# A change to a kernel

A Trainium2 kernel in raw Bass. Each change is traced through the code before it is run; then its result is given, and at the end why.

## The inputs

From the reference program:

~~~python
D_MODEL = 1024
BATCH = 1
SEQ = 512
DEPTH = 1
DEC_BATCH = 1
DEC_SEQ = 32
PAST_LEN = 256
CHUNK = 64
EPS = 1e-6
MLA_HEADS = 8
Q_LORA = 256
KV_LORA = 128
NOPE_DIM = 64
ROPE_DIM = 32
V_DIM = 64
ROPE_THETA = 10000.0
QBLK = 128
GLA_HEADS = 4
GLA_DK = 128
GLA_DV = 256
GATE_RANK = 16
GATE_TEMP = 16.0
GLA_BLOCK = 16
N_GROUPS = 4
EXPERTS_PER_GROUP = 8
N_EXPERTS = 32
TOP_K = 2
EXPERT_FF = 512
ROUTE_BLOCK = 128
IN_SPLITS = (Q_LORA, KV_LORA, ROPE_DIM, GLA_HEADS * GLA_DK, GLA_HEADS * GLA_DK, GLA_HEADS * GLA_DV, GATE_RANK, GLA_HEADS * GLA_DV, D_MODEL, D_MODEL)
IN_COLS = Q_LORA + KV_LORA + ROPE_DIM + 2 * GLA_HEADS * GLA_DK + 2 * GLA_HEADS * GLA_DV + GATE_RANK + 2 * D_MODEL
kernel_name = "streaming_mla_gla_hier_moe"
~~~

## The kernel

This version passes the check below. Parts that the changes do not touch are left out, as marked.

~~~python
from contextlib import ExitStack
import numpy as np
import concourse.bass as bass
from concourse import mybir
ALU = mybir.AluOpType
ACT = mybir.ActivationFunctionType
AX = mybir.AxisListType
F32 = mybir.dt.float32
F32R = mybir.dt.float32r
BF16 = mybir.dt.bfloat16
U32 = mybir.dt.uint32
I32 = mybir.dt.int32
P = 128
D = 1024
SEQ, DEC, PAST = 512, 32, 256
TOK = SEQ + DEC
HALF = TOK // 2
NT = 5
# ... lines 19 to 21 left out
HEADS, Q_LORA, KV_LORA, NOPE, ROPE, VD = 8, 256, 128, 64, 32, 64
QK = NOPE + ROPE
ATT_SCALE = float(1.0 / np.sqrt(QK))
GH, DK, DV, RANK = 4, 128, 256, 16
# ... lines 26 to 30 left out
NBLK = NE + NOVER
PAIRS = NE // 2
NSETS = 3
# ... lines 34 to 44 left out
CONST_AT = {}
# ... lines 46 to 52 left out
def shape_constants():
    c = np.zeros((P, NCONST), np.float32)
    def put(name, a):
        at, n = CONST_AT[name]
# ... lines 57 to 72 left out
    put("base", np.arange(NE) * float(SLOTS))
    put("steps", np.arange(1, 9) * float(SLOTS))
# ... lines 75 to 80 left out
    put("blk_start", np.arange(1, NBLK) * float(SLOTS))
    put("tok_p", (r[:, None] + 1) * valid)
    put("tok_i", np.arange(NT) * float(P) * valid)
    put("half", (r[:, None] >= SLOTS) - 4.0)
    return c
EARLY_GR = 4
# ... lines 87 to 101 stand in the diff
WT = weight_tiles()
# ... lines 103 to 123 stand in the diff
LAST_OUT = {}
for _o, (_k, _j, _w) in enumerate(OUT):
    if _w is not None:
# ... lines 127 to 133 stand in the diff
    return DEC, SEQ, SEQ, PAST + DEC
def split_columns(n):
    return 4 * P if WT[n][0] == "wa" else D
class Steps:
    def __init__(self, eng, sem):
        self.eng, self.sem, self.n = eng, sem, 0
# ... lines 140 to 144 left out
def hT_high(nc, act, i, hTf_ready, hT_hi, hT_f, hT_hi_ready):
    act.wait_ge(hTf_ready, i + 1)
    nc.scalar.copy(hT_hi[:, :, i * P:i * P + ROWS[i]], hT_f[i][:, :, 0:ROWS[i]]).then_inc(hT_hi_ready, 1)
# ... lines 148 to 162 left out
def _build(nc, t, ctx):
    def sem(name):
        return ctx.enter_context(nc.semaphore(name))
    def flat(name):
        return t[name].rearrange("a b c -> (a b) c")
    BASE = 16512
    class Region:
        def __init__(self, at):
            self.at = at
        def __call__(self, name, shape, dt=F32, after=None):
            n = 1
            for s in shape[1:]:
                n *= s
            size = n * mybir.dt.size(dt)
            h = nc.alloc_sbuf_tensor_at(name, shape, dt, offset=self.at)
            self.at += (size + 31) // 32 * 32
            return h
    R = Region(BASE)
    X = R("x_rows", [P, NT, D])
    cst = R("cst", [P, NCONST])
    mean256 = R("mean256", [P, P])
    mean128 = R("mean128", [P, P])
    ones = R("ones", [P, P])
    eps_col = R("eps_col", [P, 1])
    qlow = R("qlow", [1, P], BF16)
    khigh = R("khigh", [1, P], BF16)
    g_mix = R("g_mix", [P, KD])
    g_q = R("g_q", [P, 2])
    g_kv = R("g_kv", [P, 1])
# ... lines 192 to 197 stand in the diff
    w_g2 = R("w_g2", [RANK + 1, GH * DK])
    st_x = R("st_x", [P, 6, NT])
    meta = R("meta", [1, NOVER + 1], I32)
    G1 = R("gather_at", [P, NBLK])
    S1 = R("scatter_at", [P, NBLK])
    gidx = R("gidx", [P, 1], U32)
    sidx = [R(f"sidx{n}", [P, 1], U32) for n in range(2)]
    gate = R("gate", [P, 2, NT])
    RING = R.at
    raw = [R(f"raw{n}", [P, D]) for n in range(NRAW)]
    whi = [R(f"whi{n}", [P, D], F32R) for n in range(NHIGH)]
    wlo = [R(f"wlo{n}", [P, D], F32R) for n in range(NSPLIT)]
    HT = R.at
    hT_hi = R("hT_hi", [P, KD, TOK], F32R)
    hT_lo = R("hT_lo", [P, KD, TOK], F32R)
    ARENA = R.at
    LAST = 229344
    A = Region(ARENA)
    oa_hi = A("oa_hi", [P, 4, TOK], F32R)
    oa_lo = A("oa_lo", [P, 4, TOK], F32R)
    glr = A("glr", [RANK + 1, TOK])
    AFTER_OA = A.at
    w_kv = A("w_kv", [P, D])
    ckvA = A("ckvA", [P, KEYS])
    kpeA = A("kpeA", [P, KEYS])
    VALUES = A.at
    V = A("V", [P, 7, HEADS * VD])
# ... lines 225 to 234 stand in the diff
    kr = A("kr", [P, TOK])
# ... lines 236 to 241 stand in the diff
    cqs = Q_("cqs", [P, 2, TOK])
    rq = Q_("rq", [P, TOK])
    S_ = Region(SM)
# ... lines 245 to 284 stand in the diff
    E_ = Region(YT)
# ... lines 286 to 292 stand in the diff
    K_ = Region(RING)
    xsb = K_("xsb", [P, D])
# ... lines 295 to 298 left out
    W_ = Region(K_.at)
    parts = [W_(f"we{n}", [P, 4096]) for n in range(3 * NSETS)]
    we = [parts[1:4], parts[4:7], [parts[0], parts[7], parts[8]]]
    PART = 16384
    assert K_.at + PART >= HT and K_.at + 6 * PART <= YT and K_.at + 7 * PART <= MG and W_.at >= F_.at
    RT = W_.at
    M_ = Region(RING + 4096)
# ... lines 306 to 313 left out
    vacant = M_("vacant", [P, NBLK])
    assert M_.at <= K_.at
    Z_ = Region(K_.at + PART)
    zc = [Z_(f"zc{n}", [P, 2, D]) for n in range(NT)]
    zo = [Z_(f"zo{n}", [P, D]) for n in range(NT)]
    def con(name, rows=P):
        at, n = CONST_AT[name]
        return cst[0:rows, at:at + n]
    proj = ctx.enter_context(nc.psum_tensor("proj", [P, 2, 2, 512], F32))
    bank = ctx.enter_context(nc.psum_tensor("bank", [P, 4, 512], F32))
    rows = nc.dram_tensor("token_rows", (TOK, D), F32, kind="Internal").ap()
    ys = nc.dram_tensor("expert_out", (4 * TOK, FF), F32, kind="Internal").ap()
# ... lines 326 to 334 left out
    proj_read = [sem(f"proj_read{n}") for n in range(2)]
# ... lines 336 to 354 left out
    proj_done = sem("proj_done")
# ... lines 356 to 360 left out
    q_ready = sem("q_ready")
    cache_T = sem("cache_T")
# ... lines 363 to 392 left out
    S_ready = sem("S_ready")
    S_stored = sem("S_stored")
    osq_ready = sem("osq_ready")
# ... lines 396 to 399 left out
    mg_ready = sem("mg_ready")
# ... lines 401 to 446 left out
    y_ready = sem("y_ready")
    y_last = sem("y_last")
# ... lines 449 to 454 stand in the diff
    consts_set = sem("consts_set")
    act_seq, dve_seq = sem("act_seq"), sem("dve_seq")
    def chunk_views(L, c):
# ... lines 458 to 460 left out
        def part(at, n):
            return ex[:, at:at + n]
        late = exq[c % 2]
        return (part(0, n0).rearrange("p (h s l) -> p h s l", h=GH, s=ns),
                part(n0, n1).rearrange("p (h s l) -> p h s l", h=GH, s=ns),
                part(n0 + n1, n1).rearrange("p (h l) -> p h l", h=GH),
                late[:, 0:n1].rearrange("p (h l) -> p h l", h=GH),
                late[:, GH * P:GH * P + GH].rearrange("p (h l) -> p h l", h=GH))
    T_ = Region(RT)
# ... lines 470 to 492 left out
    def _(sp):
        def weight_source(n):
            kind, j = WT[n]
            dst = raw[n % NRAW]
# ... lines 497 to 514 left out
        def load_weights(n):
            if n >= NRAW:
                sp.wait_ge(w_split, n - NRAW + 1)
            for dst, src in weight_source(n):
                sp.dma_start(dst, src).then_inc(w_loaded[n % NRAW], 16)
# ... lines 520 to 531 left out
        for part in range(2):
            sp.dma_start(w_kv[:, part * FF:(part + 1) * FF].rearrange("p (h c) -> p h c", c=NOPE),
                         w_ukv.rearrange("p (h t c) -> p t h c", t=2, c=NOPE)[:, part]).then_inc(kv_loaded, 16)
        sp.dma_start(caches[:, 0, :, :], t["cache_ckv"].rearrange("a b (c p) d -> p (a b c) d", p=P)).then_inc(caches_loaded, 16)
# ... lines 536 to 549 stand in the diff
                sp.dma_start(t["krope_prompt"].rearrange("a b (c p) d -> p (a b c) d", p=P), kbuf[:, 0:4, :]).then_inc(lat_stored, 16)
# ... lines 551 to 564 stand in the diff
            src = w[e:e + 1] if isinstance(e, int) else w[bass.ds(e, 1)]
            sp.dma_start(we[s][part][:, :], src.rearrange("o p n -> (o p) n")).then_inc(we_loaded[s][part], 16)
        sp.wait_ge(proj_done, OUT_INDEX["wb", 7] + 1)
# ... lines 568 to 573 stand in the diff
            sp.wait_ge(h2_ready, i + 1)
            sp.dma_start(rows[i * P:i * P + ROWS[i], :], h2[0:ROWS[i], i, :]).then_inc(rows_stored, 16)
# ... lines 576 to 596 left out
        with sp.If(n_more > 0):
            with sp.Fori(0, NOVER) as b:
                with sp.If(b < n_more):
                    e = sp.value_load(meta[0:1, bass.ds(b, 1)], min_val=0, max_val=NE - 1)
                    sp.wait_ge(more_free, b + 1)
                    for part in range(3):
                        w = (w_eg, w_eu, w_ed)[part]
                        sp.dma_start(we[0][part][:, :], w[bass.ds(e, 1)].rearrange("o p n -> (o p) n")).then_inc(more_w, 16)
# ... lines 605 to 609 left out
        for i in range(NT):
# ... lines 611 to 614 left out
            dst = flat("y_prompt")[i * P:(i + 1) * P, :] if i < 4 else flat("y_sample")
            sp.dma_start(dst, zo[i][0:ROWS[i], :]).then_inc(y_stored, 16)
        sp.wait_ge(y_stored, 16 * NT)
        sp.wait_ge(S_stored, 32)
        sp.wait_ge(lat_stored, 64)
    @block.gpsimd
    def _(pool):
        def split(n):
            c = split_columns(n)
            pool.wait_ge(w_high, n + 1)
            if n >= NSPLIT:
                pool.wait_ge(proj_done, LAST_OUT[n - NSPLIT] + 1)
# ... lines 627 to 632 left out
        def low_output(h):
            two = slice(2 * h, 2 * h + 2)
            pool.wait_ge(ob_high, h + 1)
            nc.gpsimd.tensor_tensor(ob_lo[:, two, :], gqk[:, two, :], ob_hi[:, two, :].bitcast(F32),
                                    ALU.subtract).then_inc(ob_ready, 1)
        def gate_output(h):
# ... lines 639 to 646 stand in the diff
                gate_output(h)
            for h in low_outputs_after.get(WT[n], ()):
# ... lines 649 to 662 left out
        for c in range(2):
            nc.gpsimd.tensor_tensor(q_i[:, c * NT:(c + 1) * NT, :], is_blk[:, c * NT:(c + 1) * NT, :],
                                    con("tok_i").unsqueeze(2).to_broadcast([P, NT, NBLK]), ALU.mult)
# ... lines 666 to 691 left out
                    pool.wait_ge(more_stored, b * 16 + 16)
                    pool.sem_inc(more_free, 1)
# ... lines 694 to 699 stand in the diff
            nc.gpsimd.tensor_tensor(zo[i][0:r, :], zo[i][0:r, :], g_fin[0:r, :], ALU.mult).then_inc(y_ready, 1)
    @block.tensor
    def _(pe):
        ident = con("ident")
        emitted = [0]
        def take(kind, j):
            o = emitted[0]
            assert OUT[o][:2] == (kind, j), (OUT[o], kind, j)
            emitted[0] += 1
            if o >= 2:
                pe.wait_ge(proj_read[o % 2], o // 2)
            return o, o % 2
        def add_x(slot, j):
            for i in range(NT):
                r = ROWS[i]
                for half in range(2):
                    a, b = max(i * P, half * HALF), min(i * P + r, (half + 1) * HALF)
                    if a < b:
# ... lines 718 to 731 stand in the diff
                    pe.wait_ge(ob_ready, k // 2 + 1)
                at = (k * 4 + j % 4) * P if kind == "uq" else k * P
                for half in range(2):
                    mm = pe.matmul(proj[:, slot, half, 0:HALF], w[:, at:at + P], r[:, k, half * HALF:(half + 1) * HALF],
# ... lines 736 to 742 stand in the diff
            pe.wait_ge(xn_ready, i + 1)
            if i >= 2:
                pe.wait_ge(hTf_ready, i - 1)
            for k in range(KD):
                at = (k % 4) * P
                mm = pe.transpose(bank[:, 2 * (i % 2) + k // 4, at:at + r], xn[i % 2][0:r, k * P:(k + 1) * P], ident[0:r, 0:r])
            mm.then_inc(xT_ready, 1)
        pe.wait_ge(hT_ready, NT)
        product("cq", 0)
        product("cq", 1)
        product("kv", 0)
        product("kr", 0)
        product("gr", 0)
        pe.wait_ge(consts_set, 1)
        pe.wait_ge(hTf_ready, NT)
        pe.wait_ge(proj_read[1], OUT_INDEX["cq", 1] // 2 + 1)
        pe.wait_ge(proj_read[0], OUT_INDEX["cq", 0] // 2 + 1)
# ... lines 760 to 764 left out
        pe.wait_ge(proj_read[0], OUT_INDEX["kv", 0] // 2 + 1)
# ... lines 766 to 774 left out
        mm.then_inc(cache_T, 1)
# ... lines 776 to 783 left out
        pe.transpose(bank[0:DEC, 2, 256:256 + ROPE], kpeA[64:96, SEQ + PAST:KEYS], ident[64:96, 64:96]).then_inc(out_T, 1)
# ... lines 785 to 790 left out
        for b in range(7):
            o, slot = take("V", b)
            r = P if b < 6 else DEC
            pe.matmul(proj[0:r, slot, 0, :], ckvA[:, b * P:b * P + r], w_kv[:, FF:2 * FF], start=True, stop=True)\
                .then_inc(proj_done, 1)
        def keys(hp):
            o, slot = take("K", hp)
            for half in range(2):
                mm = pe.matmul(proj[:, slot, half, 0:KEYS // 2], w_kv[:, hp * P:(hp + 1) * P],
                               ckvA[:, half * (KEYS // 2):(half + 1) * (KEYS // 2)], start=True, stop=True)
            mm.then_inc(proj_done, 1)
        def scores(u):
            hp, i, a = UNITS[u]
            h = 2 * hp + a
            r, q0, k0, n = unit_shape(i)
            if i == 0 and a == 0:
                ko = OUT_INDEX["K", hp]
                pe.wait_ge(proj_read[ko % 2], ko // 2 + 1)
                pe.wait_ge(q_ready, h + 2)
# ... lines 810 to 821 left out
        def turn_probs(u):
            hp, i, a = UNITS[u]
# ... lines 824 to 830 left out
        def pv(u):
            hp, i, a = UNITS[u]
            h = 2 * hp + a
# ... lines 834 to 839 left out
            for b, kr_, vb in blocks:
                mm = pe.matmul(bank[64 * a:64 * a + 64, 3, 0:r],
                               V[0:kr_, vb, h * VD:(h + 1) * VD], probT[u % 2][0:kr_, b * r:(b + 1) * r],
                               start=(b == 0), stop=(b == len(blocks) - 1))
            mm.then_inc(pv_done, 1)
        keys(0)
        keys(1)
        NU = len(UNITS)
# ... lines 848 to 864 stand in the diff
            if c == 4:
                pe.wait_ge(gate_abs, 1)
# ... lines 867 to 871 left out
        def decays(c):
# ... lines 873 to 877 left out
            for h in range(GH):
                mm = pe.matmul(bank[:, cum_bank(c), h * P:h * P + L], la[0:L, c, h * DK:(h + 1) * DK], con("tri16")[0:L, 0:L],
                               start=True, stop=True)
            mm.then_inc(cum_done, 1)
        def turn_values(j):
            o = OUT_INDEX["gv", j]
            pe.wait_ge(proj_read[o % 2], o // 2 + 1)
# ... lines 885 to 900 left out
        for c in range(NT):
# ... lines 902 to 918 left out
            if c >= 1:
                pe.wait_ge(attT_copied, c)
# ... lines 921 to 928 stand in the diff
            if c == 4:
                pe.wait_ge(state_loaded, 16)
                state = S_smp
            elif c:
                pe.wait_ge(S_ready, c)
                state = S_st
            for n in range(8):
                h = n // 2
                out = proj[:, slot, n // 4, (n % 4) * P:(n % 4) * P + L]
# ... lines 938 to 940 left out
            mm.then_inc(proj_done, 1)
            o, slot = take("st", c)
            pe.wait_ge(kdT_copied, c + 1)
            for h in range(GH):
                mm = pe.matmul(proj[:, slot, h // 2, (h % 2) * DV:(h % 2 + 1) * DV], kdT[0:L, h, :],
                               vtok[0:L, c, h * DV:(h + 1) * DV], start=True, stop=True)
            mm.then_inc(proj_done, 1)
        def o_mean(h):
            o, slot = take("om", h)
            pe.wait_ge(osq_ready, h + 1)
            for half in range(2):
                for j in range(2):
# ... lines 953 to 971 stand in the diff
            pe.wait_ge(x_loaded[i], 32)
        pe.wait_ge(w_rt_ready, 1)
# ... lines 974 to 980 left out
        for j in range(8):
            product("wo", j)
# ... lines 983 to 985 left out
        def x2_rows(i):
# ... lines 987 to 991 left out
            else:
                _, slot = take("x2", i)
# ... lines 994 to 1013 left out
        at = bank[:, 3, 0:NBLK]
# ... lines 1015 to 1020 left out
        pe.wait_ge(proj_read[0], len([o for o in range(len(OUT)) if o % 2 == 0]))
        pe.wait_ge(proj_read[1], len([o for o in range(len(OUT)) if o % 2 == 1]))
# ... lines 1023 to 1042 left out
        def pair(it, m):
# ... lines 1044 to 1048 left out
            for s in range(2):
                u = 2 * m + s
                w = we[u % NSETS]
                for part in range(2):
                    pe.wait_ge(we_loaded[u % NSETS][part], it * 32 + 16 * (u // NSETS) + 16)
# ... lines 1054 to 1082 left out
    def _(act):
        step = Steps(act, act_seq)
        need = [0] * NRAW
        def high(n):
# ... lines 1087 to 1089 left out
            nc.scalar.copy(whi[n % NHIGH][:, 0:c], raw[n % NRAW][:, 0:c]).then_inc(w_high, 1)
        def out_of(kind, j):
            o = OUT_INDEX[kind, j]
            act.wait_ge(proj_done, o + 1)
            w = OUT[o][2]
            if w is not None and LAST_OUT[w] == o and w + NHIGH < len(WT):
                high(w + NHIGH)
            return o, proj[:, o % 2, :, 0:HALF]
        def halves(ap):
            return ap.rearrange("p (a b) -> p a b", a=2)
        def root_mean_square(junk, src, out, done):
            step(nc.scalar.activation(junk, src, ACT.Square, accum_out=out))
            step.settle()
            nc.scalar.activation(out, out, ACT.Sqrt, scale=1.0 / D, bias=eps_col[0:out.shape[0], :]).then_inc(done, 1)
# ... lines 1104 to 1116 left out
        def output_gate(j):
            o, ps = out_of("gr", j)
            nc.scalar.activation(halves(grs[:, j, :]), ps, ACT.Silu).then_inc(proj_read[o % 2], 1)
        for j in range(2):
            o, ps = out_of("cq", j)
            nc.scalar.copy(halves(cq[:, j, :]), ps)
            nc.scalar.activation(halves(cqs[:, j, :]), ps, ACT.Square).then_inc(proj_read[o % 2], 1)
        o, ps = out_of("kv", 0)
        nc.scalar.copy(halves(kvr[:, :]), ps)
        nc.scalar.activation(halves(kvs[:, :]), ps, ACT.Square).then_inc(proj_read[o % 2], 1)
        o, ps = out_of("kr", 0)
        act.wait_ge(consts_set, 1)
        nc.scalar.copy(halves(kr[:, :]), ps)
        nc.scalar.copy(halves(glr[0:RANK, :]), ps[0:RANK]).then_inc(proj_read[o % 2], 1)
        act.wait_ge(xn_ready, NT)
        output_gate(0)
        for n, root in enumerate((rq, rk)):
            act.wait_ge(lat_mean, n + 1)
            nc.scalar.activation(halves(root[:, :]), bank[:, 2 * n:2 * n + 2, 0:HALF], ACT.Sqrt, bias=eps_col[:, :]).then_inc(lat_rms, 1)
        for j in range(1, EARLY_GR):
            output_gate(j)
        for h in range(HEADS):
            o, ps = out_of("uq", h)
            nc.scalar.mul(halves(qT[:, h, :]), ps, -ATT_SCALE).then_inc(proj_read[o % 2], 1)
        for b in range(7):
            o, _ = out_of("V", b)
            r = P if b < 6 else DEC
            nc.scalar.copy(V[0:r, b, :], proj[0:r, o % 2, 0, :]).then_inc(proj_read[o % 2], 1)
        def keys(hp):
            o, _ = out_of("K", hp)
            if hp >= 2:
                act.wait_ge(scores_ready, 10 * (hp - 1))
            if hp == 0:
                act.wait_ge(cqn_ready, 1)
            for a in range(2):
                last = nc.scalar.copy(kcat[hp % 2][0:NOPE, a, :].rearrange("p (c k) -> p c k", c=2),
                                      proj[64 * a:64 * a + 64, o % 2, :, 0:KEYS // 2])
            last.then_inc(proj_read[o % 2], 1)
        keys(0)
        keys(1)
        def exps(u):
            hp, i, a = UNITS[u]
# ... lines 1159 to 1164 left out
        def copy_turned(u):
            _, i, _ = UNITS[u]
# ... lines 1167 to 1169 left out
                act.wait_ge(pv_done, u - 1)
            if i < 4:
                nc.scalar.copy(probT[u % 2][:, 0:n], bank[:, 2, 0:n]).then_inc(probT_copied, 1)
# ... lines 1173 to 1195 stand in the diff
            nc.scalar.activation(la[0:L, c, :], bank[0:L, c % 4, :], ACT.Abs).then_inc(gate_abs, 1)
        act.wait_ge(gate_abs, NT)
        for func, scale, bias in ((ACT.Exp, -1.0, 0.0), (ACT.Ln, 1.0, 1.0)):
# ... lines 1199 to 1202 left out
        def copy_decays(c):
# ... lines 1204 to 1209 left out
            nc.scalar.copy(bS[:, :, 0:L], bank[:, cum_bank(c), :].rearrange("p (h l) -> p h l", h=GH)[:, :, 0:L]).then_inc(bS_ready, 1)
        def exponentials(c):
# ... lines 1212 to 1215 left out
            if c >= 2:
                act.wait_ge(S_ready, c - 1)
# ... lines 1218 to 1221 left out
        for j in range(8):
            o, ps = out_of("gv", j)
            if j >= 2:
                act.wait_ge(gvT_done, j - 1)
            nc.scalar.copy(halves(gvT[j % 2][:, :]), ps).then_inc(proj_read[o % 2], 1)
            if j == EARLY_CUM:
# ... lines 1228 to 1233 stand in the diff
                copy_decays(c + 1)
            act.wait_ge(kdT_done, c + 1)
            if c:
                act.wait_ge(proj_done, OUT_INDEX["st", c - 1] + 1)
            nc.scalar.copy(kdT[0:L, :, :], bank[0:L, 3, :].rearrange("p (h l) -> p h l", h=GH)).then_inc(kdT_copied, 1)
            act.wait_ge(attT_done, c + 1)
            nc.scalar.copy(attT[0:L, :, 0:L], bank[0:L, 2, :].rearrange("p (h l) -> p h l", h=GH)[:, :, 0:L])\
# ... lines 1241 to 1248 stand in the diff
        def o_squares(h):
            if h >= 2:
                act.wait_ge(proj_done, OUT_INDEX["om", h - 2] + 1)
            nc.scalar.activation(osq[h % 2][:, :, :], gqk[:, 2 * h:2 * h + 2, :], ACT.Square).then_inc(osq_ready, 1)
        def o_root(h):
            o, ps = out_of("om", h)
            if h >= 2:
                act.wait_ge(og_ready, h - 1)
            nc.scalar.activation(halves(ors[h % 2][:, :]), ps, ACT.Sqrt, bias=eps_col[:, :]).then_inc(proj_read[o % 2], 1)
# ... lines 1258 to 1289 stand in the diff
            out_of("wb", j)
        for j in range(8):
            o, ps = out_of("wo", j)
            nc.scalar.copy(halves(yT[:, j, :]), ps).then_inc(x2T_read, 1)
            act.wait_ge(x2T_read, j + 1)
            act.sem_inc(proj_read[o % 2], 1)
        act.wait_ge(logits_done, 1)
        nc.scalar.copy(halves(lgT[:, :]), bank[0:64, 2:4, 0:HALF]).then_inc(lgT_copied, 1)
# ... lines 1298 to 1304 left out
        nc.scalar.activation(st_x[:, 1, :], st_x[:, 1, :], ACT.Sqrt, scale=1.0 / D, bias=eps_col[:, :]).then_inc(x2_rms, 1)
        act.wait_ge(x2_inv, 1)
        for i in range(NT):
            r = ROWS[i]
            act.wait_ge(x2_ready, i + 1)
            nc.scalar.mul(h2[0:r, i, :], X[0:r, i, :], st_x[0:r, 4, i:i + 1]).then_inc(h2_ready, 1)
# ... lines 1311 to 1314 left out
        def pair(it, m):
            for s in range(2):
                act.wait_ge(up_done, it * (2 * NSETS) + 2 * m + s + 1)
                nc.scalar.activation(hg[0:SLOTS, s, :], proj[0:SLOTS, s, 0, :], ACT.Silu).then_inc(silu_done, 1)
# ... lines 1319 to 1322 left out
        with act.If(n_more > 0):
            with act.Fori(0, NOVER) as b:
                with act.If(b < n_more):
                    act.wait_ge(more_up, b + 1)
                    nc.scalar.activation(hg[0:SLOTS, 0, :], proj[0:SLOTS, 0, 0, :], ACT.Silu).then_inc(more_silu, 1)
        def last_scale(i):
            r = ROWS[i]
            act.wait_ge(comb_inv, i + 1)
            nc.scalar.mul(zo[i][0:r, :], X[0:r, i, :], st_x[0:r, 5, i:i + 1]).then_inc(y_scaled, 1)
# ... lines 1332 to 1338 left out
    def _(dve):
        step = Steps(dve, dve_seq)
        v = nc.vector
        def out_of(kind, j):
            o = OUT_INDEX[kind, j]
            dve.wait_ge(proj_done, o + 1)
            return o, proj[:, o % 2, :, 0:HALF]
        def halves(ap):
            return ap.rearrange("p (a b) -> p a b", a=2)
# ... lines 1348 to 1394 left out
        for dst, c0, n in ((0, 0, SEQ), (SEQ + PAST, SEQ, DEC)):
# ... lines 1396 to 1399 left out
        dve.wait_ge(proj_read[o % 2], o // 2 + 1)
# ... lines 1401 to 1412 left out
        dve.wait_ge(cache_T, 1)
# ... lines 1414 to 1419 left out
        v.tensor_copy(kbuf[0:DEC, 4, :], bank[0:DEC, 2, 256:256 + ROPE]).then_inc(out_copied, 1)
# ... lines 1421 to 1426 left out
        for h in range(HEADS):
            o = OUT_INDEX["uq", h]
            dve.wait_ge(proj_read[o % 2], o // 2 + 1)
            rotate(qT[:, h, :], ((qT[64:96, h, :], 0, TOK),), q_ready)
        def maximum(u):
            hp, i, a = UNITS[u]
# ... lines 1433 to 1435 left out
        def normalise(u):
            hp, i, a = UNITS[u]
# ... lines 1438 to 1443 left out
        def copy_out(w):
            hp, i, _ = UNITS[2 * w]
# ... lines 1446 to 1450 left out
            v.tensor_tensor(oa_lo[:, hp, q0:q0 + r], src, oa_hi[:, hp, q0:q0 + r].bitcast(F32), ALU.subtract).then_inc(oa_done, 1)
# ... lines 1452 to 1467 left out
        def exponents(c):
# ... lines 1469 to 1484 left out
            v.tensor_tensor(exKd, b[:, :, L - 1:L].to_broadcast([P, GH, L]), b, ALU.subtract).then_inc(ex_arg, 1)
# ... lines 1486 to 1506 left out
        def new_state(c):
            _, _, _, _, exD = chunk_views(ROWS[c], c)
            o, _ = out_of("st", c)
            new = proj[:, o % 2, :, :].rearrange("p a (n v) -> p (a n) v", v=DV)
            state = S_smp if c == 4 else S_st
            if c == 0:
                step(v.tensor_copy(state[:, :, :], new))
            else:
                if c == 4:
                    dve.wait_ge(state_loaded, 16)
                for h in range(GH):
                    step(v.scalar_tensor_tensor(state[:, h, :], state[:, h, :], exD[:, h, :], new[:, h, :], ALU.mult, ALU.add))
# ... lines 1519 to 1527 stand in the diff
            if c:
                dve.wait_ge(attT_done, c)
            v.tensor_tensor(att[0:L, :, 0:L], bank[0:L, 1, :].rearrange("p (h l) -> p h l", h=GH)[:, :, 0:L],
# ... lines 1531 to 1536 stand in the diff
            o = OUT_INDEX["om", h]
            r2 = ors[h % 2]
            dve.wait_ge(proj_read[o % 2], o // 2 + 1)
            inverse(r2[:, :], r2[:, :])
            dve.wait_ge(og_gated, h + 1)
            og = gqk[:, 2 * h:2 * h + 2, :]
# ... lines 1543 to 1567 stand in the diff
            v.tensor_tensor(mg_lo[:, j, :], mtmp[:, :], mg_hi[:, j, :].bitcast(F32), ALU.subtract).then_inc(mg_ready, 1)
            dve.wait_ge(mg_ready, j + 1)
        dve.wait_ge(proj_done, OUT_INDEX["wo", 7] + 1)
        step(v.memset(LG[:, :, :], 0.0))
        for i in range(NT):
# ... lines 1573 to 1575 left out
            if i not in (0, 3):
                dve.wait_ge(x2_ready, i + 1)
                dve.sem_inc(proj_read[OUT_INDEX["x2", i] % 2], 1)
# ... lines 1579 to 1583 left out
        for r, a, b in ((P, 0, 4), (DEC, 4, 5)):
            step(v.tensor_tensor(LG[0:r, a:b, :], raw_logits[0:r, a:b], st_x[0:r, 4, a:b].unsqueeze(2).to_broadcast([r, b - a, GROUPS + NE]),
# ... lines 1586 to 1732 left out
        def combine(i):
# ... lines 1734 to 1736 left out
            step(v.scalar_tensor_tensor(xi, zc[i][0:r, 0, :], gate[0:r, 0, i:i + 1], xi, ALU.mult, ALU.add))
            step.settle()
            v.scalar_tensor_tensor(xi, zc[i][0:r, 1, :], gate[0:r, 1, i:i + 1], xi, ALU.mult, ALU.add).then_inc(comb_done, 1)
        combine(0)
        for i in range(NT):
            if i + 1 < NT:
                combine(i + 1)
            dve.wait_ge(comb_rms, i + 1)
# ... lines 1745 to 1750 stand in the diff
       "w_branch_a", "w_branch_b", "w_out", "w_router_group", "b_router_group", "w_router_expert",
       "b_router_expert", "w_exp_gate", "w_exp_up", "w_exp_down", "g_norm_final"]
OUTS = [("y_prompt", (1, SEQ, D)), ("y_sample", (1, DEC, D)), ("ckv_prompt", (1, 1, SEQ, KV_LORA)),
        ("krope_prompt", (1, 1, SEQ, ROPE)), ("gla_prompt", (1, 1, GH, DK, DV)), ("ckv_sample", (1, 1, DEC, KV_LORA)),
        ("krope_sample", (1, 1, DEC, ROPE)), ("gla_sample", (1, 1, GH, DK, DV))]
def kernel(**inputs):
# ... lines 1757 to 1765 left out
    t = {n: nc.dram_tensor(f"in_{n}", a.shape, mybir.dt.from_np(a.dtype), kind="ExternalInput").ap() for n, a in arrays.items()}
    for n, shape in OUTS:
        t[n] = nc.dram_tensor(f"out_{n}", shape, F32, kind="ExternalOutput").ap()
# ... lines 1769 to 1771 left out
~~~

## The check

Each version is built for the chip and then run in the instruction-level simulator with its race detector on. The run must end, and the outputs must be finite and agree with the reference within bounds. A version can fail by a data race, a semaphore race, a deadlock, NaN or inf, wrong values, a read of memory that it has not written, or a refusal by the build. The simulator fills memory that was never written with NaN and refuses most reads of bytes that still belong to an earlier tile. The race detector takes semaphore waits and drains, with what follows from them, as order. Queue order serves between TensorE's matmuls and transposes, except in the row-tile case below; on another engine it does not order a compute instruction's write after an earlier compute instruction's read, whatever the distance. It also counts as data races, when nothing orders them, two engines on one PSUM bank and 32-partition quadrant, reads included; two matmuls from different row tiles of one tiling mode into one bank and quadrant; and two Pool instructions in which different Q7 cores both read or both write the same 16 partitions, the cores being counted from each operand's start partition. A wait on an engine's compute instruction covers its earlier compute instructions. Most reads of SBUF or PSUM bytes last written under another tensor's name are refused, padding included.

## Change 1, to the kernel above

~~~diff
--- before.py
+++ after.py
@@ -87,15 +87,23 @@
 EARLY_CUM = 4
 def cum_bank(c):
     return 0 if c else 2 + EARLY_CUM % 2
+ATT_FILL = [("gr", j) for j in range(EARLY_GR, 8)] + [("gq", j) for j in range(4)] + [("gk", j) for j in range(4)]
+PARTS = 3
+def fill_part(u):
+    p = u - 1
+    if 0 <= p < PARTS * len(ATT_FILL):
+        return (*ATT_FILL[p // PARTS], p % PARTS)
+    return None
+CHUNK_FILL = {0: [("ga", 0)], 1: [("wa", 0), ("ga", 1)], 2: [("wa", 1), ("ga", 2)], 3: [("wa", 2), ("ga", 3)]}
+EARLY_A = 6
 def weight_tiles():
     t = [("cq", 0), ("cq", 1), ("kv", 0), ("kr", 0)] + [("gr", j) for j in range(EARLY_GR)] + [("uq", 0), ("uq", 1)]
-    t += [("gq", j) for j in range(4)] + [("gk", j) for j in range(4)] + [("gv", j) for j in range(8)]
-    t += [("gr", j) for j in range(EARLY_GR, 8)]
-    for j in (0, 1):
+    t += ATT_FILL + [("gv", j) for j in range(8)]
+    for j in range(EARLY_A):
         t += [("ga", j), ("wa", j)]
-    for j in (0, 1):
+    for j in range(EARLY_A):
         t += [("gb", j), ("wb", j)]
-    for j in range(2, 8):
+    for j in range(EARLY_A, 8):
         t += [("ga", j), ("wa", j), ("gb", j), ("wb", j)]
     t += [("wo", j) for j in range(8)]
     return t
@@ -103,21 +111,28 @@
 WT_INDEX = {w: n for n, w in enumerate(WT)}
 NRAW, NHIGH, NSPLIT = 3, 3, 2
 NPAIR = HEADS // 2
+UNITS = [(hp, i, a) for hp in range(HEADS // 2) for i in range(NT) for a in range(2)]
+KEYS_AT = {10: 2, 22: 3}
 def outputs():
     o = []
     for n, (k, j) in enumerate(WT):
-        if (k == "gr" and j >= EARLY_GR) or (k, j) in (("ga", 0), ("wa", 0)):
+        if (k, j) in ATT_FILL or k in ("ga", "wa") and j < EARLY_A - 1:
             continue
         o += [(k, 4 * j + m, n) for m in range(4)] if k == "uq" else [(k, j, n)]
         if (k, j) == ("uq", 1):
-            o += [("V", b, None) for b in range(7)] + [("K", hp, None) for hp in range(NPAIR)]
+            o += [("V", b, None) for b in range(7)] + [("K", hp, None) for hp in range(2)]
+            for u in range(len(UNITS)):
+                if u in KEYS_AT:
+                    o.append(("K", KEYS_AT[u], None))
+                part = fill_part(u)
+                if part and part[2] == 0:
+                    o.append((*part[:2], WT_INDEX[part[:2]]))
         if (k, j) == ("gv", 7):
             for c in range(NT):
-                if c < 4:
-                    o.append(("gr", EARLY_GR + c, WT_INDEX["gr", EARLY_GR + c]))
+                o += [(*w, WT_INDEX[w]) for w in CHUNK_FILL.get(c, ())]
                 o += [("og", c, None), ("st", c, None)]
-            o += [("ga", 0, WT_INDEX["ga", 0]), ("om", 0, None), ("om", 1, None), ("wa", 0, WT_INDEX["wa", 0]),
-                  ("om", 2, None), ("om", 3, None)]
+            o += [("wa", 3, WT_INDEX["wa", 3]), ("ga", 4, WT_INDEX["ga", 4]), ("om", 0, None), ("om", 1, None),
+                  ("wa", 4, WT_INDEX["wa", 4]), ("om", 2, None), ("om", 3, None)]
     return o + [("x2", i, None) for i in (1, 2, 4)]
 OUT = outputs()
 OUT_INDEX = {(k, j): n for n, (k, j, _) in enumerate(OUT)}
@@ -127,7 +142,6 @@
         LAST_OUT[_w] = _o
 def n_loads(w):
     return {"kr": 4, "uq": 6}.get(w[0], 1)
-UNITS = [(hp, i, a) for hp in range(HEADS // 2) for i in range(NT) for a in range(2)]
 def unit_shape(i):
     if i < 4:
         return P, i * P, 0, P * (i + 1)
@@ -192,6 +206,7 @@
     g_gla = R("g_gla", [P, 2])
     g_ffn = R("g_ffn", [P, KD])
     g_rows = R("g_rows", [P, KD])
+    G_FIN = R.at
     g_fin = R("g_fin", [P, D])
     w_rt = R("w_rt", [P, KD, 64])
     b_rt = R("b_rt", [P, GROUPS + NE])
@@ -225,10 +240,6 @@
     qT = A("qT", [P, HEADS, TOK])
     KC = A.at
     kcat = [A(f"kcat{n}", [P, 2, KEYS]) for n in range(2)]
-    rtmp = A("rtmp", [P, 2, TOK])
-    caches = A("caches", [P, 2, 2, P])
-    obuf = A("obuf", [P, NT, KV_LORA])
-    kbuf = A("kbuf", [P, NT, ROPE])
     SM = A.at
     cqn_hi = A("cqn_hi", [P, 2, TOK], F32R)
     cqn_lo = A("cqn_lo", [P, 2, TOK], F32R)
@@ -236,6 +247,11 @@
     kvr = A("kvr", [P, TOK])
     kvs = A("kvs", [P, TOK])
     rk = A("rk", [P, TOK])
+    rtmp = A("rtmp", [P, 2, TOK])
+    caches = A("caches", [P, 2, 2, P])
+    obuf = A("obuf", [P, NT, KV_LORA])
+    kbuf = A("kbuf", [P, NT, ROPE])
+    GQK = LAST - 4096 - 8 * TOK * 4
     assert A.at <= LAST - 4096, A.at
     Q_ = Region(KC)
     cq = Q_("cq", [P, 2, TOK])
@@ -245,40 +261,44 @@
     prob = [S_(f"prob{n}", [P, SEQ]) for n in range(3)]
     probT = [S_(f"probT{n}", [P, SEQ]) for n in range(2)]
     stat = S_("stat", [P, 4, len(UNITS)])
+    assert S_.at <= GQK, (S_.at, GQK)
     A0 = Region(VALUES)
     xn = [A0(f"xn{n}", [P, D]) for n in range(2)]
     hT_f = [A0(f"hT_f{n}", [P, KD, P]) for n in range(NT)]
     squares = A0("squares", [P, D])
+    gqk = nc.alloc_sbuf_tensor_at("gqk", [P, 2 * GH, TOK], F32, offset=GQK)
     G = Region(AFTER_OA)
-    OG = G.at
-    gqk = G("gqk", [P, 2 * GH, TOK])
-    AFTER_OG = G.at
     gvT = [G(f"gvT{n}", [P, TOK]) for n in range(2)]
     vtok = G("vtok", [P, NT, GH * DV])
     la = G("la", [P, NT, GH * DK])
     GS = G.at
-    S_st = G("S_st", [P, GH, DV])
     bS = G("bS", [P, GH, P])
     ex = G("ex", [P, GH * 4 * P + 2 * GH * P])
     exq = [G(f"exq{n}", [P, GH * P + GH]) for n in range(2)]
     att = G("att", [P, GH, P])
     kdT = G("kdT", [P, GH, P])
     attT = G("attT", [P, GH, P])
-    assert G.at <= LAST - 4096, G.at
+    AFTER_G = G.at
+    sg0 = G("sg0", [P, TOK])
+    S_st = G("S_st", [P, GH, DV])
+    assert G.at <= GQK, (G.at, GQK)
     S_smp = nc.alloc_sbuf_tensor_at("S_smp", [P, GH, DV], F32, offset=LAST - 4096)
     grs = nc.alloc_sbuf_tensor_at("grs", [P, 8, TOK], F32, offset=BASE)
     G2 = Region(GS)
     lmin = G2("lmin", [P, NT, GH * DK])
-    N_ = Region(AFTER_OG)
-    ob_lo = nc.alloc_sbuf_tensor_at("ob_lo", [P, 8, TOK], F32R, offset=OG)
+    N_ = Region(AFTER_OA)
+    ob_lo = N_("ob_lo", [P, 8, TOK], F32R)
     ob_hi = N_("ob_hi", [P, 8, TOK], F32R)
-    sg = [N_(f"sg{n}", [P, TOK]) for n in range(2)]
+    sg = [sg0, N_("sg1", [P, TOK])]
     mtmp = N_("mtmp", [P, TOK])
-    msum = N_("msum", [P, TOK])
+    late_sums = [N_(f"msum{n}", [P, TOK]) for n in (3, 4, 5)]
+    MG0 = N_.at
     osq = [N_(f"osq{n}", [P, 2, TOK]) for n in range(2)]
-    MG0 = N_.at
-    assert N_.at <= GS
-    ors = [nc.alloc_sbuf_tensor_at(f"ors{n}", [P, TOK], F32, offset=at) for n, at in enumerate((BASE + 8 * TOK * 4, AFTER_OA - TOK * 4))]
+    ors = [N_(f"ors{n}", [P, TOK]) for n in range(2)]
+    assert N_.at <= AFTER_G, (N_.at, AFTER_G)
+    early_sums = [nc.alloc_sbuf_tensor_at(f"msum{n}", [P, TOK], F32, offset=at)
+                  for n, at in enumerate((BASE + 8 * TOK * 4, G_FIN, AFTER_OA - TOK * 4))]
+    msum = early_sums + late_sums + late_sums[0:2]
     MG = (LAST - 2 * 8 * TOK * 4) // 32 * 32
     YT = MG - 8 * TOK * 4
     assert MG >= MG0
@@ -286,7 +306,6 @@
     yT = E_("yT", [P, 8, TOK])
     mg_hi = E_("mg_hi", [P, 8, TOK], F32R)
     mg_lo = E_("mg_lo", [P, 8, TOK], F32R)
-    msum1 = nc.alloc_sbuf_tensor_at("msum1", [P, TOK], F32, offset=E_.at - TOK * 4)
     F_ = Region(MG)
     h2 = F_("h2", [P, NT, D])
     lgT = F_("lgT", [64, TOK])
@@ -449,6 +468,7 @@
     lat_stored = sem("lat_stored")
     const_loaded = sem("const_loaded")
     sides_loaded = sem("sides_loaded")
+    g_fin_loaded = sem("g_fin_loaded")
     kv_loaded = sem("kv_loaded")
     caches_loaded = sem("caches_loaded")
     state_loaded = sem("state_loaded")
@@ -536,14 +556,13 @@
         sp.dma_start(caches[:, 1, :, 64:96], t["cache_krope"].rearrange("a b (c p) d -> p (a b c) d", p=P)).then_inc(caches_loaded, 16)
         sp.dma_start(w_g2[0:RANK, :], flat("w_gate2")).then_inc(sides_loaded, 16)
         sp.dma_start(w_g2[RANK:RANK + 1, :], t["b_gate2"]).then_inc(sides_loaded, 16)
-        sp.dma_start(g_fin[:, :], t["g_norm_final"].rearrange("(a d) -> a d", a=1).to_broadcast([P, D])).then_inc(sides_loaded, 16)
         sp.dma_start(b_rt[:, 0:GROUPS], t["b_router_group"].to_broadcast([P, GROUPS])).then_inc(sides_loaded, 16)
         sp.dma_start(b_rt[:, GROUPS:], t["b_router_expert"].to_broadcast([P, NE])).then_inc(sides_loaded, 16)
         sp.dma_start(w_rt[:, :, 0:GROUPS], flat("w_router_group").rearrange("(k p) c -> p k c", p=P)).then_inc(sides_loaded, 16)
         sp.dma_start(w_rt[:, :, GROUPS:GROUPS + NE], flat("w_router_expert").rearrange("(k p) c -> p k c", p=P)).then_inc(sides_loaded, 16)
         for n in range(NRAW, len(WT)):
             load_weights(n)
-            if n == WT_INDEX["gq", 2]:
+            if n == WT_INDEX["gr", EARLY_GR]:
                 sp.wait_ge(out_copied, 1)
                 sp.dma_start(t["ckv_prompt"].rearrange("a b (c p) d -> p (a b c) d", p=P), obuf[:, 0:4, :]).then_inc(lat_stored, 16)
                 sp.dma_start(t["ckv_sample"].rearrange("a b p d -> (a b p) d"), obuf[0:DEC, 4, :]).then_inc(lat_stored, 16)
@@ -551,14 +570,15 @@
                 sp.dma_start(t["krope_sample"].rearrange("a b p d -> (a b p) d"), kbuf[0:DEC, 4, :]).then_inc(lat_stored, 16)
             if n == WT_INDEX["gv", 5]:
                 sp.dma_start(S_smp[:, :, :], t["state_gla"].rearrange("a b h p v -> p (a b h) v")).then_inc(state_loaded, 16)
-            if n == WT_INDEX["ga", 1]:
+            if n == WT_INDEX["ga", 5]:
                 sp.wait_ge(S_ready, 4)
                 sp.dma_start(t["gla_prompt"].rearrange("a b h p v -> p (a b h) v"), S_st[:, :, :]).then_inc(S_stored, 16)
                 sp.wait_ge(S_ready, 5)
                 sp.dma_start(t["gla_sample"].rearrange("a b h p v -> p (a b h) v"), S_smp[:, :, :]).then_inc(S_stored, 16)
-            if 0 <= n - WT_INDEX["ga", 3] < NT:
-                i = n - WT_INDEX["ga", 3]
+            if 0 <= n - WT_INDEX["ga", 6] < NT:
+                i = n - WT_INDEX["ga", 6]
                 sp.wait_ge(ob_ready, GH)
+                sp.wait_ge(mg_ready, 1)
                 sp.dma_start(X[0:ROWS[i], i, :], x_src(i)).then_inc(x_loaded[i], 16)
         def load_expert(s, part, e):
             w = (w_eg, w_eu, w_ed)[part]
@@ -568,6 +588,7 @@
         sp.wait_ge(mg_ready, 8)
         for s, part in ((0, 0), (0, 1), (0, 2), (1, 0), (1, 1)):
             load_expert(s, part, s)
+        sp.dma_start(g_fin[:, :], t["g_norm_final"].rearrange("(a d) -> a d", a=1).to_broadcast([P, D])).then_inc(g_fin_loaded, 16)
         sp.wait_ge(proj_done, OUT_INDEX["wo", 7] + 1)
         load_expert(2, 0, 2)
         for i in range(NT):
@@ -639,8 +660,8 @@
             two = slice(2 * h, 2 * h + 2)
             pool.wait_ge(osq_ready, h + 1)
             nc.gpsimd.tensor_tensor(gqk[:, two, :], gqk[:, two, :], grs[:, two, :], ALU.mult).then_inc(og_gated, 1)
-        gates_after = {("wa", 0): (0, 1), ("ga", 1): (2, 3)}
-        low_outputs_after = {("ga", 1): (0,), ("wa", 1): (1,), ("gb", 0): (2,), ("wb", 0): (3,)}
+        gates_after = {("wa", 4): (0, 1), ("ga", 5): (2, 3)}
+        low_outputs_after = {("ga", 5): (0,), ("wa", 5): (1,), ("gb", 0): (2,), ("wb", 0): (3,)}
         for n in range(len(WT)):
             split(n)
             for h in gates_after.get(WT[n], ()):
@@ -694,6 +715,7 @@
         for s in range(2):
             pool.wait_ge(ys_stored[s], 16 * PAIRS)
         pool.sem_inc(all_stored, 1)
+        pool.wait_ge(g_fin_loaded, 16)
         for i in range(NT - 1):
             r = ROWS[i]
             pool.wait_ge(y_scaled, i + 1)
@@ -718,14 +740,18 @@
                         pe.matmul(proj[:, slot, half, a - half * HALF:b - half * HALF], X[0:r, i, j * P:(j + 1) * P],
                                   ident[0:r, a - i * P:b - i * P], start=False, stop=False)
         def product(kind, j):
-            o, slot = take(kind, j)
+            taken = take(kind, j)
+            product_part(kind, j, taken, 0, 1)
+        def product_part(kind, j, taken, part, parts):
+            o, slot = taken
             n = OUT[o][2]
             hi, lo = whi[n % NHIGH], wlo[n % NSPLIT]
             nk, rhi, rlo = {"uq": (2, cqn_hi, cqn_lo), "wa": (4, oa_hi, oa_lo), "wb": (8, ob_hi, ob_lo),
                             "wo": (8, mg_hi, mg_lo)}.get(kind, (KD, hT_hi, hT_lo))
             terms = [(k, w, r) for k in range(nk) for w, r in ((hi, rhi), (hi, rlo), (lo, rhi))]
             pe.wait_ge(w_split, n + 1)
-            for m, (k, w, r) in enumerate(terms):
+            size = len(terms) // parts
+            for m, (k, w, r) in list(enumerate(terms))[part * size:(part + 1) * size]:
                 if (kind, j) == ("wo", 0) and m % 3 == 0:
                     pe.wait_ge(mg_ready, k + 1)
                 if (kind, j) == ("wb", 0) and m % 6 == 0:
@@ -736,7 +762,8 @@
                                    start=(m == 0), stop=(m == len(terms) - 1))
                 if kind == "wo" and m == 0:
                     add_x(slot, j)
-            mm.then_inc(proj_done, 1)
+            if part == parts - 1:
+                mm.then_inc(proj_done, 1)
         pe.wait_ge(const_loaded, 112)
         for i in range(NT):
             r = ROWS[i]
@@ -848,17 +875,19 @@
         for u in range(NU + 3):
             if u < NU:
                 scores(u)
-                if u % 10 == 0 and u // 10 in (1, 2):
-                    keys(u // 10 + 1)
+                if u in KEYS_AT:
+                    keys(KEYS_AT[u])
+            fill = fill_part(u)
+            if fill:
+                kind, j, part = fill
+                if part == 0:
+                    filling = take(kind, j)
+                product_part(kind, j, filling, part, PARTS)
             if 2 <= u < NU + 2:
                 turn_probs(u - 2)
             if u >= 3:
                 pv(u - 3)
-        for j in range(4):
-            product("gq", j)
-        for j in range(4):
-            product("gk", j)
-        pe.wait_ge(sides_loaded, 112)
+        pe.wait_ge(sides_loaded, 96)
         pe.wait_ge(oa_done, 20)
         for c in range(NT):
             L = ROWS[c]
@@ -921,8 +950,8 @@
             for h in range(GH):
                 mm = pe.transpose(bank[0:L, 2, h * P:h * P + L], att[0:L, h, 0:L], ident[0:L, 0:L])
             mm.then_inc(attT_done, 1)
-            if c < 4:
-                product("gr", EARLY_GR + c)
+            for kind, j in CHUNK_FILL.get(c, ()):
+                product(kind, j)
             o, slot = take("og", c)
             pe.wait_ge(attT_copied, c + 1)
             state = None
@@ -953,19 +982,19 @@
                     mm = pe.matmul(proj[:, slot, half, 0:HALF], mean256[:, :], osq[h % 2][:, j, half * HALF:(half + 1) * HALF],
                                    start=(j == 0), stop=(j == 1))
             mm.then_inc(proj_done, 1)
-        product("ga", 0)
+        product("wa", 3)
+        product("ga", 4)
         o_mean(0)
         o_mean(1)
-        product("wa", 0)
+        product("wa", 4)
         o_mean(2)
         o_mean(3)
-        product("ga", 1)
-        product("wa", 1)
-        product("gb", 0)
-        product("wb", 0)
-        product("gb", 1)
-        product("wb", 1)
-        for j in range(2, 8):
+        product("ga", 5)
+        product("wa", 5)
+        for j in range(EARLY_A):
+            product("gb", j)
+            product("wb", j)
+        for j in range(EARLY_A, 8):
             for kind in ("ga", "wa", "gb", "wb"):
                 product(kind, j)
         for i in range(NT):
@@ -1173,23 +1202,35 @@
             else:
                 nc.scalar.copy(probT[u % 2][:, 0:2 * DEC], bank[:, 2, 0:2 * DEC])
                 nc.scalar.copy(probT[u % 2][0:DEC, 2 * DEC:3 * DEC], bank[0:DEC, 2, 2 * DEC:3 * DEC]).then_inc(probT_copied, 1)
+        def evict(kind, j):
+            o, ps = out_of(kind, j)
+            if kind == "gr":
+                nc.scalar.copy(halves(grs[:, j, :]), ps).then_inc(proj_read[o % 2], 1)
+            if kind == "gq":
+                if j == 0:
+                    act.wait_ge(lat_stored, 64)
+                    act.wait_ge(q_ready, HEADS)
+                    act.wait_ge(cache_T, 1)
+                nc.scalar.mul(halves(gqk[:, j, :]), ps, float(DK) ** -0.5).then_inc(proj_read[o % 2], 1)
+            if kind == "gk":
+                nc.scalar.copy(halves(gqk[:, 4 + j, :]), ps).then_inc(proj_read[o % 2], 1)
         NU = len(UNITS)
         for u in range(NU + 2):
             if u < NU:
                 exps(u)
-                if u % 10 == 0 and u // 10 in (1, 2):
-                    keys(u // 10 + 1)
+                if u in KEYS_AT:
+                    keys(KEYS_AT[u])
             if u >= 2:
                 copy_turned(u - 2)
+            fill = fill_part(u)
+            if fill and fill[2] == PARTS - 1:
+                evict(*fill[:2])
         act.wait_ge(pv_done, NU)
         act.wait_ge(oa_done, NU // 2)
-        act.wait_ge(lat_stored, 64)
-        for j in range(4):
-            o, ps = out_of("gq", j)
-            nc.scalar.mul(halves(gqk[:, j, :]), ps, float(DK) ** -0.5).then_inc(proj_read[o % 2], 1)
-        for j in range(4):
-            o, ps = out_of("gk", j)
-            nc.scalar.copy(halves(gqk[:, 4 + j, :]), ps).then_inc(proj_read[o % 2], 1)
+        late = grs[:, EARLY_GR:8, :]
+        o = OUT_INDEX["gr", 7]
+        act.wait_ge(proj_read[o % 2], o // 2 + 1)
+        step(nc.scalar.activation(late, late, ACT.Silu))
         for c in range(NT):
             L = ROWS[c]
             act.wait_ge(gate_min, c + 1)
@@ -1228,6 +1269,12 @@
                 copy_decays(0)
             if j == EARLY_CUM + 1:
                 exponentials(0)
+        def gate_value(n, kind, j):
+            o, ps = out_of(kind, j)
+            if j >= 1:
+                u = OUT_INDEX[("wa", "wb")[n], j - 1]
+                act.wait_ge(proj_read[u % 2], u // 2 + 1)
+            nc.scalar.activation(halves(sg[n][:, :]), ps, ACT.Sigmoid).then_inc(proj_read[o % 2], 1)
         for c in range(NT):
             L = ROWS[c]
             if c + 1 < NT:
@@ -1241,8 +1288,11 @@
                 .then_inc(attT_copied, 1)
             if c + 1 < NT:
                 exponentials(c + 1)
-            if c < 4:
-                output_gate(EARLY_GR + c)
+            for kind, j in CHUNK_FILL.get(c, ()):
+                if kind == "ga":
+                    gate_value(0, "ga", j)
+                else:
+                    out_of("wa", j)
             o, _ = out_of("og", c)
             src = proj[:, o % 2, :, :].rearrange("p a (n l) -> p (a n) l", n=4)[:, :, 0:L]
             nc.scalar.copy(gqk[:, :, c * P:c * P + L], src).then_inc(proj_read[o % 2], 1)
@@ -1258,32 +1308,27 @@
         def o_high(h):
             act.wait_ge(og_ready, h + 1)
             nc.scalar.copy(ob_hi[:, 2 * h:2 * h + 2, :], gqk[:, 2 * h:2 * h + 2, :]).then_inc(ob_high, 1)
-        def gate_value(n, kind, j):
-            o, ps = out_of(kind, j)
-            if j >= 1:
-                u = OUT_INDEX[("wa", "wb")[n], j - 1]
-                act.wait_ge(proj_read[u % 2], u // 2 + 1)
-            nc.scalar.activation(halves(sg[n][:, :]), ps, ACT.Sigmoid).then_inc(proj_read[o % 2], 1)
         ogo = OUT_INDEX["og", 4]
         act.wait_ge(proj_read[ogo % 2], ogo // 2 + 1)
+        out_of("wa", 3)
         o_squares(0)
         o_squares(1)
-        gate_value(0, "ga", 0)
+        gate_value(0, "ga", 4)
         o_root(0)
         o_squares(2)
         o_root(1)
         o_squares(3)
-        out_of("wa", 0)
+        out_of("wa", 4)
         o_high(0)
         o_root(2)
         o_high(1)
         o_root(3)
-        gate_value(0, "ga", 1)
+        gate_value(0, "ga", 5)
         o_high(2)
-        out_of("wa", 1)
+        out_of("wa", 5)
         o_high(3)
         for j in range(8):
-            if j >= 2:
+            if j >= EARLY_A:
                 gate_value(0, "ga", j)
                 out_of("wa", j)
             gate_value(1, "gb", j)
@@ -1519,9 +1564,16 @@
             step.settle()
             v.nop().then_inc(S_ready, 1)
             dve.sem_inc(proj_read[o % 2], 1)
-        dve.wait_ge(sides_loaded, 112)
+        dve.wait_ge(sides_loaded, 96)
         v.tensor_tensor(w_rt[:, :, :], w_rt[:, :, :], g_ffn[:, :].unsqueeze(2).to_broadcast([P, KD, 64]), ALU.mult)\
             .then_inc(w_rt_ready, 1)
+        def branch(n, j):
+            g = OUT_INDEX[("ga", "gb")[n], j]
+            dve.wait_ge(proj_read[g % 2], g // 2 + 1)
+            o, ps = out_of(("wa", "wb")[n], j)
+            dst = mtmp if n else msum[j]
+            v.tensor_tensor(halves(dst[:, :]), ps, halves(sg[n][:, :]), ALU.mult).then_inc(proj_read[o % 2], 1)
+            dve.wait_ge(proj_read[o % 2], o // 2 + 1)
         for c in range(NT):
             L = ROWS[c]
             dve.wait_ge(att_done, c + 1)
@@ -1531,6 +1583,9 @@
                             con("causal")[0:L, 0:L].unsqueeze(1).to_broadcast([L, GH, L]), ALU.mult).then_inc(att_masked, 1)
             if c + 1 < NT:
                 exponents(c + 1)
+                for kind, j in CHUNK_FILL.get(c, ()):
+                    if kind == "wa":
+                        branch(0, j)
                 decayed(c + 1)
             new_state(c)
         def normed_output(h):
@@ -1543,25 +1598,19 @@
             for n in range(2):
                 last = v.scalar_tensor_tensor(og[:, n, :], og[:, n, :], g_gla[:, n:n + 1], r2[:, :], ALU.mult, ALU.mult)
             last.then_inc(og_ready, 1)
-        def branch(n, j):
-            g = OUT_INDEX[("ga", "gb")[n], j]
-            dve.wait_ge(proj_read[g % 2], g // 2 + 1)
-            o, ps = out_of(("wa", "wb")[n], j)
-            dst = mtmp if n else msum1 if j == 1 else msum
-            v.tensor_tensor(halves(dst[:, :]), ps, halves(sg[n][:, :]), ALU.mult).then_inc(proj_read[o % 2], 1)
-            dve.wait_ge(proj_read[o % 2], o // 2 + 1)
+        branch(0, 3)
         normed_output(0)
-        branch(0, 0)
+        branch(0, 4)
         normed_output(1)
         normed_output(2)
         normed_output(3)
         dve.wait_ge(S_stored, 32)
-        branch(0, 1)
+        branch(0, 5)
         for j in range(8):
-            if j >= 2:
+            if j >= EARLY_A:
                 branch(0, j)
             branch(1, j)
-            step(v.tensor_tensor(mtmp[:, :], mtmp[:, :], (msum1 if j == 1 else msum)[:, :], ALU.add))
+            step(v.tensor_tensor(mtmp[:, :], mtmp[:, :], msum[j][:, :], ALU.add))
             step.settle()
             step(v.tensor_copy(mg_hi[:, j, :], mtmp[:, :]))
             step.settle()
@@ -1745,6 +1794,7 @@
             v.reciprocal(st_x[0:ROWS[i], 5, i:i + 1], st_x[0:ROWS[i], 2, i:i + 1]).then_inc(comb_inv, 1)
         i, r = NT - 1, ROWS[NT - 1]
         dve.wait_ge(comb_inv, NT)
+        dve.wait_ge(g_fin_loaded, 16)
         v.scalar_tensor_tensor(zo[i][0:r, :], X[0:r, i, :], st_x[0:r, 5, i:i + 1], g_fin[0:r, :], ALU.mult, ALU.mult)\
             .then_inc(y_last, 1)
 INS = ["x_prompt", "x_sample", "cache_ckv", "cache_krope", "state_gla", "w_in", "w_uq", "w_ukv", "w_gate2", "b_gate2",
~~~

### Trace

**1. The diff, hunk by hunk.**
- Tables: ATT_FILL (gr4..7, gq0..3, gk0..3) in three parts, CHUNK_FILL and EARLY_A = 6. `WT` and `OUT` are reordered, and K2 and K3 come at units 10 and 22.
- SBUF: rtmp/caches/obuf/kbuf move to the end of A. gqk moves to fixed GQK. S_st and new sg0 go to the end of G. ob_lo, ob_hi, sg1, mtmp, three sums, osq and ors start at AFTER_OA. Three early sums lie in X, g_fin and glr bytes.
- Semaphore g_fin_loaded is new, and sides_loaded drops to 96.
- SP: latent stores, S stores, X loads and the g_fin load move.
- Pool: the tables are rekeyed and a g_fin wait is added.
- PE: product is split into parts, and fills are placed in attention and chunks.
- ACT: evict, one late Silu, and gates and squares reordered.
- DVE: early branches, msum[j], and a g_fin wait.

**2. Output order.** Does PE `take` agree with `OUT`? Unit 1 has p=0 and takes gr4. Unit 10 takes K2, then p=9 part 0, gq fill number 3 (gr7). Unit 22 takes K3, then fill 7 (gq3). Unit 36 has p=35 and finishes gk3. `OUT` appends K first and then the fill at part 0, as PE does. K never falls between parts of one fill, so the held slot stays held. Chunk 1 gives wa0, ga1, og1, st1 on both sides. The tail is wa3, ga4, om0, om1, wa4, om2, om3, also equal. The asserts in `take` hold.

**3. Can a fill deadlock?** gr4 needs K0 read, and ACT copies K0 before unit 0. At unit 10 the fill needs gr6, which ACT evicts at unit 9. In chunk 1, ga1 needs st0 read, which DVE does in `new_state(0)` before c=1. ACT's `gate_value(0,"ga",1)` needs `branch(0,0)`. DVE reaches that after `exponents(2)`, whose inputs ACT copied earlier in its iteration. No cycle appears in printed lines.

**4. gqk over live attention scratch.** With SEQ+PAST+DEC = 800 keys, A sizes after AFTER_OA are w_kv 4096, ckvA 3200, kpeA 3200, V 14336, qT 17408 and kcat 12800. So SM = +55040, rtmp begins at +72448, and kbuf ends at +82048. GQK = 229344-4096-17408 = 207840. The rtmp tail can overlap gqk. `scores` uses `wait_ge(q_ready, h + 2)`, so the count reaches 9, while evict waits only for 8. Is the last rotation uncovered? DVE issues all rotations before any `maximum(u)`, and the unit's exps follow that DVE work through the score chain. A wait on a later DVE instruction covers earlier ones under the stated check. obuf and kbuf are covered by `act.wait_ge(lat_stored, 64)`, and caches by cache_T.

**5. Space.** G is gvT 4352 + vtok 20480 + la 10240 = 35072 = GS. Then bS reaches 37120, ex 49408, exq0 51488, exq1 53568, att 55616, kdT 57664 and attT 59712 = AFTER_G. sg0 reaches 61888 and S_st 65984. N_ is ob_lo and ob_hi 34816, sg1 36992, mtmp 39168, three sums 45696, osq0 50048, osq1 54400 and ors 58752. So `N_.at <= AFTER_G` holds by 960 bytes. `G.at <= GQK` needs AFTER_OA <= 141856, and the S_ assert needs about 141920. AFTER_OA is about 135.5 KB (decimal) plus the bytes of cst. NCONST is left out, so that assert cannot be totalled.

**6. osq against the last chunk.** osq formerly ended below GS by assert; it now lies over ex and exq. Which chunk reads remain when osq is written? `late[:, GH * P:GH * P + GH]` is exD, 2048 bytes into exq[c % 2]. For c=4 that is exq0, at 49408+2048 = 51456..51472. osq1 spans 50048..54400, so exD is inside it.

The reader is DVE `new_state(4)`, four times: `state[:, h, :], exD[:, h, :], new[:, h, :]`. It follows `out_of("st", 4)`. The writer is ACT `o_squares(1)`: `nc.scalar.activation(osq[h % 2]..., ACT.Square)`.

What precedes the writer? For h=1 the `if h >= 2` wait is absent. ACT waited for proj_read of og4, which is its own increment, and `out_of("wa", 3)` waits for proj_done of wa3.

**7. Does wa3 imply st4 was read?** The order is og4, st4, wa3. `take` waits on the slot of o-2, which is og4, read by ACT. st4 has the other slot. ga4 is the first output that needs DVE's `dve.sem_inc(proj_read[o % 2], 1)` for st4. ACT issues `o_squares(1)` before `gate_value(0, "ga", 4)`. PE's own st4 matmuls wait on kdT_copied, not on the new state.

Could the weight path order it? `out_of("wa",3)` calls `high` for ga5, three tiles later. Its load is issued by SP before `sp.wait_ge(S_ready, 4)` and `sp.wait_ge(S_ready, 5)`, since those stand after `load_weights(n)`. Pool's split waits on w_high and proj_done. `exponentials(4)` waits only for S_ready 3. Nothing printed links DVE's exD reads to ACT's write. The write after read across two engines is unordered on any schedule, even if wa3's matmuls usually outlast the four DVE instructions. The Trainium skill's architecture page says the engines run in parallel and synchronize only through semaphores.

**8. Other overlays.** osq0 covers ex's tail, last used in chunk 3, and exq0's exponentials, read by `decayed(4)` before the kdT path that ACT waits on and then by og4's matmuls, whose output ACT has copied. `o_root(0)` waits om0, later in PE order than their matmul reads, so that closes. msum3 over ex is written by DVE after a proj_read wait on wa3.

**9. sg0 against mg_hi.** MG = 229344-34816 = 194528, so mg_hi spans 194528..211936. sg0 = AFTER_OA+59712, at least 195200 plus cst and at most 201568 by the assert. It lies inside mg_hi, over columns of index below 5. `gate_value(0, "ga", j)` still writes sg0 at j = 6 and 7, after those mg_hi columns were filled. The wo products then read bytes last written as sg0. That is a second fault, reached much later.

**10. Remaining moves.** X loads wait mg_ready 1, after msum0 is read. The g_fin load follows mg_ready 8, and both readers wait g_fin_loaded. Removing one side load gives 6×16 = 96. The late Silu waits for gr7's read, which covers gr4..6.

**11. Weighing.** If the build's space assert holds, the first fault met is the unordered pair on exq0/osq1 at the end of the chunk loop. The sg0/mg_hi clobber comes at the wo products. The forecast is a data race reported between ACT's `o_squares(1)` and DVE's `new_state(4)`.

Verdict before the run: it fails with a data race (chance of passing: 4 in 100).

### Result

The version failed with a data race.

~~~text
RaceCondition: Single-core race (core 0)
WRITE(osq1_147) without proper synchronization with prior op READ(exq0_129) which is DVE instruction #358, but this WRITE is only synchronized with DVE instructions through #357.
Prior Instruction I-7424 : DVE TensorScalarPtr wait:S[state_loaded]>=16 out=[dt.float32@S_smp_136_set:[[1024, 128], [1, 256]]] in=[dt.float32@S_smp_136_set:[[1024, 128], [1, 256]], dt.float32@exq0_129_set+512:[[516, 128], [1, 1]], dt.float32@proj_set+1024:[[2048, 128], [1, 256]]] op0=AluOpType.mult reverse0=False op1=AluOpType.add reverse1=False apply_transpose=False is_tensor_scalar_addr=False is_scalar_tensor_tensor=True is_tensor_tensor_scan=False negate_second_output=False  update:S[dve_seq]++1
Current Instruction I-6467 : ACT Activation out=[dt.float32@osq1_147_set:[[1088, 128], [1, 1088]]] in=[dt.float32@gqk_122_set+1088:[[4352, 128], [1, 1088]], 0, 1, 0] func=ActivationFunctionType.Square  update:S[osq_ready]++1
~~~

## Trying a fix

Steps 6 and 7: osq1 is `o_squares(1)`; DVE #358 is `new_state(4)` at h = 0, reading exq0+512, while ACT is synchronized only through #357. S_ready 5 supplies the missing order. Step 9's sg0 over mg_hi needs other bytes for gates 6 and 7.

~~~diff
--- before.py
+++ after.py
@@ -294,4 +294,7 @@
     late_sums = [N_(f"msum{n}", [P, TOK]) for n in (3, 4, 5)]
     MG0 = N_.at
+    sg_late = nc.alloc_sbuf_tensor_at("sg_late", [P, TOK], F32, offset=MG0)
+    def gate_buffer(n, j):
+        return sg_late if n == 0 and j >= EARLY_A else sg[n]
     osq = [N_(f"osq{n}", [P, 2, TOK]) for n in range(2)]
     ors = [N_(f"ors{n}", [P, TOK]) for n in range(2)]
@@ -1275,5 +1278,5 @@
                 u = OUT_INDEX[("wa", "wb")[n], j - 1]
                 act.wait_ge(proj_read[u % 2], u // 2 + 1)
-            nc.scalar.activation(halves(sg[n][:, :]), ps, ACT.Sigmoid).then_inc(proj_read[o % 2], 1)
+            nc.scalar.activation(halves(gate_buffer(n, j)[:, :]), ps, ACT.Sigmoid).then_inc(proj_read[o % 2], 1)
         for c in range(NT):
             L = ROWS[c]
@@ -1312,4 +1315,5 @@
         act.wait_ge(proj_read[ogo % 2], ogo // 2 + 1)
         out_of("wa", 3)
+        act.wait_ge(S_ready, NT)
         o_squares(0)
         o_squares(1)
@@ -1573,5 +1577,5 @@
             o, ps = out_of(("wa", "wb")[n], j)
             dst = mtmp if n else msum[j]
-            v.tensor_tensor(halves(dst[:, :]), ps, halves(sg[n][:, :]), ALU.mult).then_inc(proj_read[o % 2], 1)
+            v.tensor_tensor(halves(dst[:, :]), ps, halves(gate_buffer(n, j)[:, :]), ALU.mult).then_inc(proj_read[o % 2], 1)
             dve.wait_ge(proj_read[o % 2], o // 2 + 1)
         for c in range(NT):
~~~

The fifth S_ready increment follows the settled state update, which needs nothing that ACT issues after the new wait. Gates 6 and 7 take the first 2176 bytes of osq0, dead after om2. They end at most at 141856 + 47872 = 189728, below mg_hi at 194528, and yT is written there only after mg_ready 8. The main risk is another hidden overlay fault in the untested tail; the printed waits appear to cover it, so a pass is likely. Chance of passing: 86 in 100.

The patched version passed the check.

The run confirms that the wait on S_ready orders the squares behind the last state update; the patched version was not run on a chip. The patch cures the race. No run tested the `sg_late` hunks alone, so they are not proven. The change's early gates and attention fills stay. Given up is any overlap of `o_squares(0)` with `new_state(4)`. As `exD` lies in `osq1` alone, the wait could stand just before `o_squares(1)`; that placement was not run, and for `osq0` it would rest on the order behind `decayed(4)`, whose lines are left out.

## Why change 1 failed

An engine that overwrites scratch must wait on a semaphore raised after the other engine's last read. The rule comes from the architecture page: engines are ordered only through semaphores. Before the change `assert N_.at <= GS` kept `osq` below the chunk scratch.

The `sg0` fault, found by reading alone, has another rule: a buffer still being written must not share bytes with results that are already filled and still to be read.

A chip has the same hazard. wa3's matmuls give DVE time, but a late DVE would read squares as the decay (not run).

The trace in hindsight. The forecast was right. Steps 6 and 7 decided it.

Step 2, "gq fill number 3 (gr7)": it is a gr fill; gq begins at index 4.

Step 4, "The rtmp tail can overlap gqk": `AFTER_OA` is at least 135424 even without `cst`, so `rtmp` starts at 207872 or above and lies wholly inside `gqk`. Its closure through the score chain rests on left-out lines. In the same step, "so the count reaches 9" does not follow: the wait stands under `if i == 0 and a == 0`, so `h` is at most 6 and `scores` asks for at most 8, the count that `evict` waits for.

Step 8, "after a proj_read wait on wa3": before the write, `branch` waits for ga3's proj_read and wa3's proj_done; wa3's proj_read wait comes after it. Its claim on `decayed(4)` rests on left-out lines.

The build's space asserts held. No run reported the second fault, `sg0` in `mg_hi`: the first run stopped before it, and the patched version lacks it, since `gate_buffer` sends the ga gates with j >= EARLY_A to `sg_late`.

To carry over. When a buffer is moved over scratch of a loop that just ended, find the last iteration's readers on each engine, and check that the new writer waits on a semaphore raised after those reads, not on an output whose slot reuse covers only another result.
